# Encoder layer with gated convolution, latent attention, two feed-forwards and normalisation

A Trainium2 kernel in raw Bass, and a series of changes to it. Each change is traced through the code, then its result is given.

The kernel keeps 256 tokens resident in `resid` and runs a convolution module, a feed-forward block, latent attention and a second feed-forward block over them, each followed by additions into `resid`. Weights stream in groups through the four-slot ring `raw`; the scalar engine writes `w_hi`, the GpSimd or vector engine writes the remainder `w_lo`, and the tensor engine sums three products of high and low parts in `ps`. Norms split their work: the scalar engine handles token tile 0 and the vector engine token tile 1 of `ytmp`, which the tensor engine then transposes. Ordering between engines is by counting semaphores such as `group_used`, `out_added` and `conv_step`, whose thresholds are worked out from group and loop indices. On the vector engine, many dependent instructions are separated by waits on its own semaphores, among them `chain` through `link`.

## The inputs

The reference program's inputs, by name, type and shape:

~~~text
x: float32 [1, 256, 2048]
positions: int32 [1, 256]
attn_norm_g: float32 [2, 2048]
ffn_norm_g: float32 [2, 2048]
final_norm_g: float32 [2048]
conv_w_pw1: float32 [1, 2048, 4096]
conv_b_pw1: float32 [1, 4096]
conv_w_dw: float32 [1, 31, 2048]
conv_b_dw: float32 [1, 2048]
conv_ln_g: float32 [1, 2048]
conv_ln_b: float32 [1, 2048]
conv_w_pw2: float32 [1, 2048, 2048]
conv_b_pw2: float32 [1, 2048]
mla_w_dq: float32 [1, 2048, 512]
mla_q_norm_g: float32 [1, 512]
mla_w_uq: float32 [1, 512, 3072]
mla_w_dkv: float32 [1, 2048, 576]
mla_kv_norm_g: float32 [1, 512]
mla_w_ukv: float32 [1, 512, 4096]
mla_w_o: float32 [1, 2048, 2048]
swa_w_qkv: float32 [0, 2048, 2560]
swa_b_qkv: float32 [0, 2560]
swa_sinks: float32 [0, 32]
swa_w_o: float32 [0, 2048, 2048]
swa_b_o: float32 [0, 2048]
ffn_w_gate: float32 [2, 2048, 5632]
ffn_w_up: float32 [2, 2048, 5632]
ffn_w_down: float32 [2, 5632, 2048]
~~~

## The kernel

This version passes the check below. Parts that the changes do not touch are left out, as marked.

~~~python
from contextlib import ExitStack
from fractions import Fraction
import numpy as np
import concourse.bass as bass
from concourse import mybir
from concourse.alu_op_type import AluOpType as ALU
F32 = mybir.dt.float32
F32R = mybir.dt.float32r
I32 = mybir.dt.int32
ACT = mybir.ActivationFunctionType
AX = mybir.AxisListType
P = 128
D = 2048
S = 256
TT = S // P
KT = D // P
DFF = 5632
CH = 512
GK = 4
KG = KT // GK
RING = 4
EPS = 1e-6
TAPS = 31
HALO = TAPS - 1
CC = D // CH
CM = CH // P
HEADS = 16
NOPE = 128
ROPE = 64
VD = 128
LORA = 512
LT = LORA // P
QH = NOPE + ROPE
KVH = NOPE + VD
PAIRS = HEADS // 2
SM_SCALE = float(QH) ** -0.5
NEG = -1e30
FC = DFF // CH
G_PW1 = 0
G_PW2 = G_PW1 + 2 * CC * KG
G_FFN0 = G_PW2 + CC * KG
G_DQ = G_FFN0 + 3 * FC * KG
G_DKV = G_DQ + KG
G_KR = G_DKV + KG
G_ATT = G_KR + 1
G_WO = G_ATT + 2 * PAIRS
G_FFN1 = G_WO + CC * KG
G_END = G_FFN1 + 3 * FC * KG
POOL_LO = G_FFN0 + 3
R_ATTN, R_FFN, R_LNG, R_LNB, R_BDW, R_QN, R_KVN = 0, 32, 64, 80, 96, 112, 116
R_ALL = 120
PI = Fraction(314159265358979323846264338327950288419716939937510582097494, 10 ** 59)
TURN_BITS = 12
TURN_PIECES = 5
def turn_pieces():
    q = int((1 / (2 * PI)) * 2 ** (TURN_BITS * TURN_PIECES))
    out = []
    for j in range(TURN_PIECES):
        shift = TURN_BITS * (TURN_PIECES - 1 - j)
        out.append(float(((q >> shift) & (2 ** TURN_BITS - 1)) * 2.0 ** (shift - TURN_BITS * TURN_PIECES)))
    return out
def encoder(nc, x, positions, attn_norm_g, ffn_norm_g, final_norm_g, conv_w_pw1, conv_b_pw1, conv_w_dw,
            conv_b_dw, conv_ln_g, conv_ln_b, conv_w_pw2, conv_b_pw2, mla_w_dq, mla_q_norm_g, mla_w_uq,
            mla_w_dkv, mla_kv_norm_g, mla_w_ukv, mla_w_o, ffn_w_gate, ffn_w_up, ffn_w_down, inv_freq, out):
    ctx = ExitStack()
    with ctx:
        def sb(name, shape, dt=F32):
            return ctx.enter_context(nc.sbuf_tensor(name, shape, dt))
        def sem(name):
            return ctx.enter_context(nc.semaphore(name))
        resid = sb("resid", [P, TT, D])
        ytmp = sb("ytmp", [P, TT, D])
        x_hi = sb("x_hi", [P, KT, S], F32R)
        x_lo = sb("x_lo", [P, KT, S], F32R)
        raw = sb("raw", [P, RING, GK * CH])
        w_hi = sb("w_hi", [P, RING, GK * CH], F32R)
        w_lo = sb("w_lo", [P, RING, GK * CH], F32R)
        a_hi = sb("a_hi", [P, 2, LT, S], F32R)
        a_lo = sb("a_lo", [P, 2, LT, S], F32R)
        row_bc = sb("row_bc", [P, D])
        scratch = sb("scratch", [P, 3584])
        ident = sb("ident", [P, P])
        tap_col = sb("tap_col", [P, TAPS, KT])
        vec_col = sb("vec_col", [P, R_ALL])
        bias1_col = sb("bias1_col", [P, 2 * KT])
        mask = sb("mask", [P, 3 * P])
        cos2 = sb("cos2", [P, TT, ROPE])
        sin2 = sb("sin2", [P, TT, ROPE])
        pos_i = sb("pos_i", [P, TT], I32)
        pos_f = sb("pos_f", [P, TT])
        stat = sb("stat", [P, 2])
        rstd = sb("rstd", [P, 2])
        newton = sb("newton", [P, 2])
        bn = sb("bn", [P, TT, CC, 6])
        mv = sb("mv", [P, TT, 2])
        shift = sb("shift", [P, TT])
        nmax = sb("nmax", [P, 4])
        esum = sb("esum", [P, 4])
        erec = sb("erec", [P, 4])
        ps = ctx.enter_context(nc.psum_tensor("ps", [P, 8, 512], F32))
        conv_out = ytmp[:, :, :].rearrange("p t (m s) -> p (t m) s", s=S)
        vec_row = ytmp[0:R_ALL, 0, 0:P]
        bias1_row = ytmp[0:2 * KT, 0, P:2 * P]
        tap_row = ytmp[0:4 * TAPS, 0, 2 * P:6 * P].rearrange("p (q c) -> p q c", q=4)
        o = 0
        ang, a_top, a_low, frac, turns = [scratch[:, 64 * TT * n:64 * TT * n + 32 * TT].rearrange(
            "p (t f) -> p t f", t=TT) for n in range(5)]
        whole = scratch[:, 640:640 + 32 * TT].rearrange("p (t f) -> p t f", t=TT)
        freq = scratch[:, 768:768 + 32]
        vbuf = scratch[:, 0:CM * (S + HALO)].rearrange("p (m s) -> p m s", m=CM)
        o = CM * (S + HALO)
        acc = scratch[:, o:o + CM * S].rearrange("p (m s) -> p m s", m=CM)
        glu_sig = scratch[:, o + CM * S:o + 2 * CM * S].rearrange("p (m s) -> p m s", m=CM)
        taps = scratch[:, o + 2 * CM * S:o + 2 * CM * S + TAPS * CM].rearrange("p (w m) -> p w m", m=CM)
        z_buf, z_sig, z_act = [scratch[:, 1024 * n:1024 * n + 1024].rearrange("p (b f) -> p b f", b=2)
                               for n in range(3)]
# ... lines 117 to 131 left out
        def hi32(ap):
            return ap.bitcast(F32)
# ... lines 134 to 156 left out
        glu_done = sem("glu_done")
        conv_step = sem("conv_step")
        conv_tr = sem("conv_tr")
        z_done = sem("z_done")
        z_sig_done = sem("z_sig_done")
        z_act_done = sem("z_act_done")
        out_added = sem("out_added")
        ff_sig_done = sem("ff_sig_done")
        ff_h_done = sem("ff_h_done")
# ... lines 166 to 185 left out
        def val(n0, i=None, per=0):
            return n0 if i is None else i * per + n0
        def wait_lo(eng, g, i=None, per=0):
            if g < POOL_LO:
                eng.wait_ge(lo_pool, val(g + 1, i, per))
            else:
                eng.wait_ge(lo_dve, val(g - POOL_LO + 1, i, per))
        def norm_counts(n):
            return KT * n
# ... lines 195 to 197 left out
            def load(src, g, i=None, per=0, cols=CH, tiles=GK):
                slot = g % RING
                if g >= RING:
                    wait_lo(sp, g - RING, i, per)
                sp.dma_start(raw[:, slot, 0:tiles * cols].rearrange("p (k n) -> p k n", k=tiles),
                             src).then_inc(raw_in[slot], 16)
            def tile_rows(w, rows, cols):
                return w.rearrange("(k p) n -> p k n", p=P)[:, rows, cols]
# ... lines 206 to 209 left out
            def pw1_loads(c, i=None):
                base = 0 if i is None else i * CH
                for part, off in ((0, D), (1, 0)):
                    for j in range(KG):
                        load(tile_rows(w1, slice(GK * j, GK * j + GK), bass.ds(base + off + CH * c, CH)),
                             G_PW1 + 2 * KG * c + KG * part + j, i, 2 * KG)
# ... lines 216 to 218 left out
            def square_loads(w, g0):
                with sp.Fori(0, CC) as i:
                    for j in range(KG):
                        load(tile_rows(w, slice(GK * j, GK * j + GK), bass.ds(i * CH, CH)), g0 + j, i, KG)
# ... lines 223 to 231 left out
                def down(g, c, i=None, per=0):
                    base = 0 if i is None else i * CH
                    for n in range(CC):
                        load(wd[bass.ds(base + CH * c, CH), CH * n:CH * n + CH].rearrange("(k p) n -> p k n", p=P),
                             g + n, i, per)
# ... lines 237 to 265 left out
        def _(pool):
# ... lines 267 to 274 left out
            def lo(g, i=None, per=0):
                pool.wait_ge(hi_done, val(g + 1, i, per))
                pool.tensor_tensor(w_lo[:, g % RING, :], raw[:, g % RING, :], hi32(w_hi[:, g % RING, :]),
                                   ALU.subtract).then_inc(lo_pool, 1)
# ... lines 279 to 283 left out
            for t in range(TT):
                pool.tensor_tensor(resid[:, t, :], resid[:, t, :], row_bc[:, :], ALU.add).then_inc(out_added, 1)
            with pool.Fori(0, G_PW2 // RING) as i:
                for g in range(RING):
# ... lines 288 to 299 left out
        def _(act):
            def rows(v):
                return v.rearrange("(t p) -> t p", p=P)
# ... lines 303 to 314 left out
            def hi(g, i=None, per=0):
                slot = g % RING
                act.wait_ge(raw_in[slot], val(16 * (g // RING + 1), i, 16 * per // RING))
                if g >= RING:
                    act.wait_ge(group_used, val(g - RING + 1, i, per))
                act.activation(w_hi[:, slot, :], raw[:, slot, :], ACT.Copy).then_inc(hi_done, 1)
            def norm(n, nth, gain):
                if nth == 0:
                    act.wait_ge(x_in, 16 * TT)
                    act.wait_ge(vec_done, 3)
                else:
                    act.wait_ge(out_added, ADDED[n])
                act.activation(ytmp[:, 0, :], resid[:, 0, :], ACT.Square, accum_out=stat[:, 0:1]).then_inc(sq_act, 1)
                act.wait_ge(rstd_ready, RSTD[n])
                act.activation(ytmp[:, 0, :], resid[:, 0, :], ACT.Copy, scale=rstd[:, 0:1]).then_inc(y_act, 1)
                for k in range(KT):
                    if k % 2 == 0:
                        act.wait_ge(x_tr, XT[n] + k // 2 + 1)
                    act.activation(x_hi[:, k, :], ps[:, k // 2, S * (k % 2):S * (k % 2) + S], ACT.Copy,
                                   scale=vec_col[:, gain + k:gain + k + 1]).then_inc(xhi_done, 1)
# ... lines 335 to 339 left out
            def gate_sigmoid(c, i=None):
# ... lines 341 to 343 left out
                if i is not None:
                    act.wait_ge(glu_done, val(CM + 1, i, CM + 1))
                for m in range(CM):
                    col = CM * c + KT + m if i is None else i * CM + CM * c + KT + m
                    act.activation(glu_sig[:, m, :], ps[:, m // 2, S * (m % 2):S * (m % 2) + S], ACT.Sigmoid,
                                   bias=bias1_col[:, bass.ds(col, 1)]).then_inc(glu_sig_done, 1)
# ... lines 350 to 364 left out
            def square(g0, have4=False):
                if have4:
                    for j in range(3):
                        hi(g0 + 4 + j)
                    with act.Fori(0, CC - 1) as i:
                        for j in range(KG):
                            hi(g0 + 7 + j, i, KG)
                else:
                    with act.Fori(0, CC) as i:
                        for j in range(KG):
                            hi(g0 + 3 + j, i, KG)
            square(G_PW2, have4=True)
            def ffn(l, g0):
                hi(g0 + 3)
                def gate_sig(i=None):
                    for t in range(TT):
                        act.wait_ge(group_used, val(g0 + (KG if i is None else 3 * KG), i, 3 * KG))
                        act.activation(ff_sig[:, t, :], ps[:, t, :], ACT.Sigmoid).then_inc(ff_sig_done, 1)
                def hidden(c0, i=None):
                    for b in range(2):
                        act.wait_ge(ff_tr, val(2 * (FC * l + c0) + b + 1, i, 2))
                        act.activation(a_hi[:, 0, 2 * b:2 * b + 2, :].rearrange("p k s -> p (k s)"), ps[:, 4 + b, :],
                                       ACT.Copy).then_inc(ahi_done, 1)
                for j in range(4, 8):
                    hi(g0 + j)
                gate_sig()
                for j in range(8, 12):
                    hi(g0 + j)
                with act.Fori(0, FC - 1) as i:
                    for j in range(12, 15):
                        hi(g0 + j, i, 12)
                    hidden(0, i)
                    for t in range(TT):
                        act.wait_ge(group_used, val(g0 + 12, i, 12))
                        act.activation(ff_sig[:, t, :], ps[:, t, :], ACT.Sigmoid).then_inc(ff_sig_done, 1)
                    for j in range(15, 24):
                        hi(g0 + j, i, 12)
                hidden(FC - 1)
                for j in range(3):
                    if g0 + 3 * KG * FC + j < G_END:
                        hi(g0 + 3 * KG * FC + j)
# ... lines 406 to 410 left out
            def latent(which, bank, gain):
                dst = c_q if which == 0 else c_kv
                act.activation(dst[:, 0, :], ps[:, bank, :], ACT.Square, accum_out=stat[:, 0:1]).then_inc(sq_act, 1)
                act.wait_ge(rstd_ready, 5 + which)
                act.activation(dst[:, 0, :], ps[:, bank, :], ACT.Copy, scale=rstd[:, 0:1]).then_inc(y_act, 1)
# ... lines 416 to 455 left out
                                       accum_out=esum[:, 2 * a + q:2 * a + q + 1]).then_inc(exp_done, 1)
            pair_project(G_ATT, 0)
            pair_exp(0)
            with act.Fori(0, (PAIRS - 2) // 2) as i:
                for u in range(2):
                    pair_project(G_ATT + 2 + 2 * u, 1 + u, i)
                    pair_out(u, i)
                    pair_exp(1 + u, i)
            pair_project(G_ATT + 2 * (PAIRS - 1), PAIRS - 1)
            pair_out(PAIRS - 2)
            pair_exp(PAIRS - 1)
            pair_out(PAIRS - 1)
            square(G_WO)
            norm(5, 3, R_FFN + KT)
            ffn(1, G_FFN1)
            act.wait_ge(out_added, TT)
            act.dma_start(row_bc[:, :], final_norm_g.rearrange("(a d) -> a d", a=1).to_broadcast([P, D])).then_inc(final_g_in, 16)
            act.wait_ge(out_added, ADDED[6])
            act.activation(ytmp[:, 0, :], resid[:, 0, :], ACT.Square, accum_out=stat[:, 0:1]).then_inc(sq_act, 1)
        @block.vector
        def _(dve):
            links = [0]
            def link(ins):
                links[0] += 1
                ins.then_inc(chain, 1)
                dve.wait_ge(chain, links[0])
            def lo(g, i=None, per=0):
                dve.wait_ge(hi_done, val(g + 1, i, per))
                dve.tensor_tensor(w_lo[:, g % RING, :], raw[:, g % RING, :], hi32(w_hi[:, g % RING, :]),
                                  ALU.subtract).then_inc(lo_dve, 1)
            def inv_sqrt():
                link(dve.tensor_scalar(newton[:, :].bitcast(I32), stat[:, :].bitcast(I32), 1, None, ALU.logical_shift_right))
                link(dve.tensor_scalar(rstd[:, :].bitcast(I32), newton[:, :].bitcast(I32), -1.0, float(0x5F3759DF),
                                       ALU.mult, ALU.add))
                for step in range(4):
                    link(dve.tensor_tensor(newton[:, :], rstd[:, :], rstd[:, :], ALU.mult))
                    link(dve.tensor_tensor(newton[:, :], newton[:, :], stat[:, :], ALU.mult))
                    link(dve.tensor_scalar(newton[:, :], newton[:, :], -0.5, 1.5, ALU.mult, ALU.add))
                    last = dve.tensor_tensor(rstd[:, :], rstd[:, :], newton[:, :], ALU.mult)
                    if step < 3:
                        link(last)
                return last
            def mean_square(n, width):
                dve.wait_ge(sq_act, n)
                link(dve.tensor_scalar(stat[:, :], stat[:, :], 1.0 / width, EPS, ALU.mult, ALU.add))
            def norm(n, nth, gain):
                if nth:
                    dve.wait_ge(out_added, ADDED[n])
                link(dve.tensor_tensor_reduce(out=ytmp[:, 1, :], in0=resid[:, 1, :], in1=resid[:, 1, :], scale=1.0,
                                              scalar=0.0, op0=ALU.mult, op1=ALU.add, accum_out=stat[:, 1:2]))
                mean_square(SQ[n], D)
                inv_sqrt().then_inc(rstd_ready, 1)
                dve.wait_ge(rstd_ready, RSTD[n])
                dve.tensor_scalar(ytmp[:, 1, :], resid[:, 1, :], rstd[:, 1:2], None, ALU.mult).then_inc(y_dve, 1)
                for k in range(KT):
                    if k % 2 == 0:
                        dve.wait_ge(xhi_done, norm_counts(n) + k + 2)
                    dve.scalar_tensor_tensor(x_lo[:, k, :], ps[:, k // 2, S * (k % 2):S * (k % 2) + S],
                                             vec_col[:, gain + k:gain + k + 1], hi32(x_hi[:, k, :]),
                                             ALU.mult, ALU.subtract).then_inc(xlo_done, 1)
            dve.wait_ge(vec_t, 1)
            dve.tensor_copy(vec_col[:, :], ps[:, 0, 0:R_ALL]).then_inc(vec_done, 1)
            dve.tensor_copy(bias1_col[:, :], ps[:, 0, P:P + 2 * KT]).then_inc(vec_done, 1)
            dve.tensor_copy(tap_col[:, :, :].rearrange("p w t -> p (w t)"), ps[:, 1, 0:TAPS * KT]).then_inc(vec_done, 1)
            dve.wait_ge(x_in, 16 * TT)
            dve.wait_ge(vec_done, 3)
            norm(0, 0, R_ATTN)
            link(dve.tensor_copy(pos_f[:, :], pos_i[:, :]))
            for t in range(TT):
                link(dve.tensor_scalar(ang[:, t, :], freq, pos_f[:, t:t + 1], None, ALU.mult))
            link(dve.tensor_scalar(a_top.bitcast(I32), ang.bitcast(I32), -4096, None, ALU.bitwise_and))
            link(dve.tensor_tensor(a_low, ang, a_top, ALU.subtract))
            link(dve.memset(turns, 0.0))
            for piece in reversed(turn_pieces()):
                for part in (a_low, a_top):
                    link(dve.tensor_scalar(whole.bitcast(I32), part, piece, None, ALU.mult))
                    link(dve.scalar_tensor_tensor(frac, part, piece, whole.bitcast(I32), ALU.mult, ALU.subtract))
                    link(dve.tensor_tensor(turns, turns, frac, ALU.add))
            magic = 1.5 * 2.0 ** 23
            for quarter, dst in ((0.25, cos2), (0.0, sin2)):
                link(dve.tensor_scalar(frac, turns, quarter, None, ALU.add))
                link(dve.tensor_scalar(whole, frac, magic, magic, ALU.add, ALU.subtract))
                link(dve.tensor_tensor(frac, frac, whole, ALU.subtract))
                link(dve.tensor_scalar(frac, frac, float(2 * PI), None, ALU.mult))
                for half in range(2):
                    dve.tensor_scalar(dst[:, :, 32 * half:32 * half + 32], frac, 3.1415925, -3.1415925,
                                      ALU.min, ALU.max).then_inc(turn_ready, 1)
                dve.wait_ge(turn_ready, 2 if dst is cos2 else 4)
            dve.memset(vbuf[:, :, 0:HALO], 0.0).then_inc(conv_step, 1)
            with dve.Fori(0, CC) as c:
                dve.wait_ge(conv_step, val(1, c, CM * TAPS))
                dve.tensor_copy(taps, tap_col[:, :, bass.ds(c * CM, CM)]).then_inc(glu_done, 1)
                for m in range(CM):
                    if m == 0:
                        dve.wait_ge(group_used, val(G_PW1 + 2 * KG, c, 2 * KG))
                    dve.wait_ge(glu_sig_done, val(m + 1, c, CM))
                    dve.scalar_tensor_tensor(vbuf[:, m, HALO:], ps[:, 2 + m // 2, S * (m % 2):S * (m % 2) + S],
                                             bias1_col[:, bass.ds(c * CM + m, 1)], glu_sig[:, m, :],
                                             ALU.add, ALU.mult).then_inc(glu_done, 1)
                for w in range(TAPS):
                    for m in range(CM):
                        n = CM * w + m
                        if w == 0:
                            dve.wait_ge(glu_done, val(m + 2, c, CM + 1))
                            dve.tensor_scalar(acc[:, m, :], vbuf[:, m, 0:S], taps[:, 0, m:m + 1],
                                              vec_col[:, bass.ds(c * CM + R_BDW + m, 1)],
                                              ALU.mult, ALU.add).then_inc(conv_step, 1)
                            continue
                        dve.wait_ge(conv_step, val(n - CM + 2, c, CM * TAPS))
                        dst = acc[:, m, :] if w < TAPS - 1 else \
                            conv_out[:, bass.ds(c * CM + m, 1), :].rearrange("p k s -> p (k s)")
                        dve.scalar_tensor_tensor(dst, vbuf[:, m, w:w + S], taps[:, w, m:m + 1], acc[:, m, :],
                                                 ALU.mult, ALU.add).then_inc(conv_step, 1)
            for c in range(CC):
                for t in range(TT):
                    dve.wait_ge(conv_tr, TT * c + t + 1)
                    last = dve.bn_stats(bn[:, t, c, :], ps[:, TT * c + t, :])
            link(last)
            for t in range(TT):
                link(dve.bn_aggr(mv[:, t, :], bn[:, t, :, :].rearrange("p c s -> p (c s)")))
            link(dve.tensor_scalar(stat[:, :], mv[:, :, 1], EPS, None, ALU.add))
            link(inv_sqrt())
            dve.scalar_tensor_tensor(shift[:, :], mv[:, :, 0], -1.0, rstd[:, :], ALU.mult, ALU.mult).then_inc(rstd_ready, 1)
            for c in range(CC):
                dve.tensor_scalar(ytmp[:, 1, CH * c:CH * c + CH], ps[:, TT * c + 1, :], mv[:, 1, 0:1], rstd[:, 1:2],
                                  ALU.subtract, ALU.mult).then_inc(y_dve, 1)
            for b in range(KT // 2):
                dve.wait_ge(x_tr, XT[1] + b + 1)
                if b >= 2:
                    dve.wait_ge(z_act_done, b - 1)
                for kk in range(2):
                    k = 2 * b + kk
                    dve.tensor_scalar(z_buf[:, b % 2, S * kk:S * kk + S], ps[:, b, S * kk:S * kk + S],
                                      vec_col[:, R_LNG + k:R_LNG + k + 1], vec_col[:, R_LNB + k:R_LNB + k + 1],
                                      ALU.mult, ALU.add).then_inc(z_done, 1)
                dve.wait_ge(z_sig_done, b + 1)
                if b >= 2:
                    dve.wait_ge(xlo_done, norm_counts(1) + 2 * b - 2)
                dve.tensor_tensor(z_act[:, b % 2, :], z_buf[:, b % 2, :], z_sig[:, b % 2, :],
                                  ALU.mult).then_inc(z_act_done, 1)
            def square(g0, split=True):
                with dve.Fori(0, CC // 2) as i:
                    for n in range(2):
                        for j in range(KG if split else 0):
                            lo(g0 + 3 + KG * n + j, i, 2 * KG)
                        for t in range(TT):
                            dve.wait_ge(group_used, val(g0 + KG * n + KG, i, 2 * KG))
                            cols = bass.ds(i * (2 * CH) + CH * n, CH)
                            dve.tensor_tensor(resid[:, t, cols], resid[:, t, cols], ps[:, 2 * n + t, :],
                                              ALU.add).then_inc(out_added, 1)
            dve.wait_ge(out_added, TT)
            square(G_PW2, split=False)
            def ffn(l, g0, added):
                def hidden(c0, i=None):
                    for b in range(2):
                        dve.wait_ge(ahi_done, val(AHI[l] + 2 * c0 + b + 1, i, 2))
                        dve.tensor_tensor(a_lo[:, 0, 2 * b:2 * b + 2, :].rearrange("p k s -> p (k s)"), ps[:, 4 + b, :],
                                          hi32(a_hi[:, 0, 2 * b:2 * b + 2, :]).rearrange("p k s -> p (k s)"),
                                          ALU.subtract).then_inc(alo_done, 1)
                def gate_mul(c0, i=None):
                    for t in range(TT):
                        dve.wait_ge(ff_sig_done, val(2 * (FC * l + c0) + t + 1, i, 2))
                        dve.tensor_tensor(ff_h[:, t, :], ps[:, t, :], ff_sig[:, t, :], ALU.mult).then_inc(ff_h_done, 1)
                def up_mul(c0, used, i=None):
                    for t in range(TT):
                        dve.wait_ge(group_used, val(used, i, 12))
                        dve.wait_ge(ff_h_done, val(4 * (FC * l + c0) + t + 1, i, 4))
                        dve.tensor_tensor(ff_h[:, t, :], ff_h[:, t, :], ps[:, 2 + t, :], ALU.mult).then_inc(ff_h_done, 1)
                def add(n, used, i=None):
                    for t in range(TT):
                        dve.wait_ge(group_used, val(used, i, 12))
                        cols = slice(CH * n, CH * n + CH)
                        dve.tensor_tensor(resid[:, t, cols], resid[:, t, cols], ps[:, 4 + (2 * n + t) % 4, :],
                                          ALU.add).then_inc(out_added, 1)
                lo(g0 + 3)
                for j in range(4, 8):
                    lo(g0 + j)
                gate_mul(0)
                for j in range(8, 11):
                    lo(g0 + j)
                up_mul(0, g0 + 8)
                lo(g0 + 11)
                with dve.Fori(0, FC - 1) as i:
                    for j in range(12, 15):
                        lo(g0 + j, i, 12)
                    hidden(0, i)
                    gate_mul(1, i)
                    for j in range(15, 19):
                        lo(g0 + j, i, 12)
                    up_mul(1, g0 + 16, i)
                    lo(g0 + 19, i, 12)
                    for n in range(CC):
                        lo(g0 + 20 + n, i, 12)
                        add(n, g0 + 17 + n, i)
                hidden(FC - 1)
                end = g0 + 3 * KG * FC
                for n in range(CC):
                    if n < 3 and end + n < G_END:
                        lo(end + n)
                    add(n, end - KG + n + 1)
# ... lines 656 to 683 left out
            def rope_a4(n):
                return rope_a[:, 0:TT * n * ROPE].rearrange("p (t h r) -> p t h r", t=TT, h=n)
            def rope_b4(n):
                return rope_b[:, 0:TT * n * ROPE].rearrange("p (t h r) -> p t h r", t=TT, h=n)
            def table(tab, n):
                return tab[:, :, :].rearrange("p t (h r) -> p t h r", h=1).to_broadcast([P, TT, n, ROPE])
# ... lines 690 to 719 left out
            def pair_out(h, i=None):
                for a in range(2):
                    dve.wait_ge(xhi_done, val(norm_counts(4) + 2 * h + a + 1, i, 4))
                    dst, high = (x_lo[:, 2 * h + a, :], x_hi[:, 2 * h + a, :]) if i is None else \
                        (x_lo[:, bass.ds(i * 4 + 2 * h + a, 1), :].rearrange("p k s -> p (k s)"),
                         x_hi[:, bass.ds(i * 4 + 2 * h + a, 1), :].rearrange("p k s -> p (k s)"))
                    dve.tensor_tensor(dst, ps[:, 6 + a, 0:S], hi32(high), ALU.subtract).then_inc(xlo_done, 1)
            def pair_keys(g, h, i=None):
                dve.wait_ge(group_used, val(g + 2, i, 4))
                dve.tensor_copy(v_sb.rearrange("p t f -> p (t f)"), ps[:, 3, :]).then_inc(v_done, 1)
                dve.wait_ge(qr_tr, val(h + 1, i, 2))
                dve.tensor_copy(qrT, ps[:, 1, S:2 * S]).then_inc(qr_done, 1)
            def pair_softmax(h, i=None):
                for a in range(2):
                    dve.wait_ge(scored, val(2 * h + a + 1, i, 4))
                    dve.scalar_tensor_tensor(prob[:, a, :], ps[:, 4 + a, 0:3 * P], SM_SCALE, mask[:, :],
                                             ALU.mult, ALU.add).then_inc(prob_done, 1)
                    for q, (lo_, hi_) in enumerate(((0, P), (P, 3 * P))):
                        dve.wait_ge(prob_done, val(7 * h + a + 1, i, 14))
                        dve.tensor_reduce(nmax[:, 2 * a + q:2 * a + q + 1], prob[:, a, lo_:hi_], AX.X, ALU.max,
                                          negate=True).then_inc(max_done, 1)
                dve.wait_ge(exp_done, val(4 * h + 4, i, 8))
                dve.reciprocal(erec[:, :], esum[:, :]).then_inc(prob_done, 1)
                dve.wait_ge(prob_done, val(7 * h + 3, i, 14))
                for a in range(2):
                    for q, (lo_, hi_) in enumerate(((0, P), (P, 3 * P))):
                        dve.tensor_scalar(prob[:, a, lo_:hi_], prob[:, a, lo_:hi_], erec[:, 2 * a + q:2 * a + q + 1],
                                          None, ALU.mult).then_inc(prob_done, 1)
            pair_project(G_ATT, 0)
            pair_keys(G_ATT, 0)
            pair_softmax(0)
            with dve.Fori(0, (PAIRS - 2) // 2) as i:
                for u in range(2):
                    g = G_ATT + 2 + 2 * u
                    pair_project(g, 1 + u, i)
                    pair_out(u, i)
                    pair_keys(g, 1 + u, i)
                    pair_softmax(1 + u, i)
            g = G_ATT + 2 * (PAIRS - 1)
            pair_project(g, PAIRS - 1)
            pair_out(PAIRS - 2)
            pair_keys(g, PAIRS - 1)
            pair_softmax(PAIRS - 1)
            pair_out(PAIRS - 1)
            square(G_WO)
            norm(5, 3, R_FFN + KT)
            ffn(1, G_FFN1, 0)
            dve.wait_ge(out_added, ADDED[6])
            link(dve.tensor_tensor_reduce(out=ytmp[:, 1, :], in0=resid[:, 1, :], in1=resid[:, 1, :], scale=1.0,
                                          scalar=0.0, op0=ALU.mult, op1=ALU.add, accum_out=stat[:, 1:2]))
            mean_square(7, D)
            link(inv_sqrt())
            dve.wait_ge(final_g_in, 16)
            for t in range(TT):
                dve.scalar_tensor_tensor(ytmp[:, t, :], resid[:, t, :], rstd[:, t:t + 1], row_bc[:, :],
                                         ALU.mult, ALU.mult).then_inc(y_dve, 1)
        @block.tensor
        def _(pe):
            def w_rows(tensor, slot, cols=CH):
                return tensor[:, slot, 0:(GK * CH // cols) * cols].rearrange("p (k n) -> p k n", n=cols)
            def product(dst, pairs, first, last, skip=False):
                for n, (lhsT, rhs) in enumerate(pairs):
                    ins = pe.matmul(dst, lhsT, rhs, start=first and n == 0, stop=last and n == len(pairs) - 1,
                                    skip_group_check=skip)
                return ins
            def three(a_h, a_l, b_h, b_l):
                return [(a_h, b_h), (a_h, b_l), (a_l, b_h)]
            def token_group(g, i, per, j, banks, xh, xl, kt0, n_groups, waits=None):
                wait_lo(pe, g, i, per)
                slot = g % RING
                wh, wl = w_rows(w_hi, slot), w_rows(w_lo, slot)
                for kk in range(GK):
                    for t in range(TT):
                        k = kt0 + kk
                        ins = product(ps[:, banks[t], :],
                                      three(xh[:, k, P * t:P * t + P], xl[:, k, P * t:P * t + P], wh[:, kk, :], wl[:, kk, :]),
                                      j == 0 and kk == 0, j == n_groups - 1 and kk == GK - 1)
                ins.then_inc(group_used, 1)
            def transposes(n):
                for b in range(KT // 2):
                    for kk in range(2):
                        for t in range(TT):
                            ins = pe.transpose(ps[:, b, S * kk + P * t:S * kk + P * t + P],
                                               ytmp[:, t, P * (2 * b + kk):P * (2 * b + kk) + P], ident[:, :])
                    ins.then_inc(x_tr, 1)
            pe.wait_ge(small_in, 16 * 11)
            pe.wait_ge(consts, 2)
            pe.transpose(ps[:, 0, 0:R_ALL], vec_row, ident[0:R_ALL, 0:R_ALL])
            pe.transpose(ps[:, 0, P:P + 2 * KT], bias1_row, ident[0:2 * KT, 0:2 * KT])
            for q in range(4):
                ins = pe.transpose(ps[:, 1, 4 * TAPS * q:4 * TAPS * q + 4 * TAPS], tap_row[:, q, :],
                                   ident[0:4 * TAPS, 0:4 * TAPS])
            ins.then_inc(vec_t, 1)
            pe.wait_ge(y_act, 1)
            pe.wait_ge(y_dve, 1)
            transposes(0)
            def channel_group(g, i, j, bank0, first):
                wait_lo(pe, g, i, 2 * KG)
                slot = g % RING
                wh, wl = w_rows(w_hi, slot), w_rows(w_lo, slot)
                if first:
                    pe.wait_ge(xlo_done, GK * (j + 1))
                for kk in range(GK):
                    k = GK * j + kk
                    for m in range(CM):
                        cols = slice(P * m, P * m + P)
                        ins = product(ps[:, bank0 + m // 2, S * (m % 2):S * (m % 2) + S],
                                      [(wh[:, kk, cols], x_hi[:, k, :]), (wh[:, kk, cols], x_lo[:, k, :]),
                                       (wl[:, kk, cols], x_hi[:, k, :])],
                                      j == 0 and kk == 0 and m % 2 == 0, j == KG - 1 and kk == GK - 1, skip=True)
                ins.then_inc(group_used, 1)
            def channel_chunk(c, i=None):
                for j in range(KG):
                    if i is not None and j == 0:
                        pe.wait_ge(glu_sig_done, val(CM, i, CM))
                    channel_group(G_PW1 + 2 * KG * c + j, i, j, 0, i is None)
                for j in range(KG):
                    if i is not None and j == 0:
                        pe.wait_ge(glu_done, val(CM + 1, i, CM + 1))
                    channel_group(G_PW1 + 2 * KG * c + KG + j, i, j, 2, False)
            channel_chunk(0)
            with pe.Fori(0, CC - 1) as i:
                channel_chunk(1, i)
            pe.wait_ge(glu_done, (CM + 1) * CC)
            for c in range(CC):
                pe.wait_ge(conv_step, CM * TAPS * (c + 1) + 1)
                for t in range(TT):
                    for m in range(CM):
                        ins = pe.transpose(ps[:, TT * c + t, P * m:P * m + P],
                                           conv_out[:, CM * c + m, P * t:P * t + P], ident[:, :])
                    ins.then_inc(conv_tr, 1)
            pe.wait_ge(y_act, 1 + CC)
            pe.wait_ge(y_dve, 1 + CC)
            transposes(1)
            def square(g0, x_count, added):
                with pe.Fori(0, CC // 2) as i:
                    for n in range(2):
                        for j in range(KG):
                            pe.wait_ge(xlo_done, x_count + GK * (j + 1))
                            if j == 0:
                                pe.wait_ge(out_added, val(added - 1 + n, i, 2 * TT))
                            token_group(g0 + KG * n + j, i, 2 * KG, j, (2 * n, 2 * n + 1), x_hi, x_lo, GK * j, KG)
            square(G_PW2, norm_counts(1), TT)
            def ffn(l, g0, x_count, added):
                def half(g, c0, i, part):
                    for j in range(KG):
                        if i is None and part == 0:
                            pe.wait_ge(xlo_done, x_count + GK * (j + 1))
                        token_group(g + j, i, 12, j, (2 * part, 2 * part + 1), x_hi, x_lo, GK * j, KG)
                def hidden(c0, i=None):
                    pe.wait_ge(ff_h_done, val(4 * (FC * l + c0) + 4, i, 4))
                    for b in range(2):
                        pe.wait_ge(out_added, val(added + TT * CC * (c0 - 1) + 5 + b, i, TT * CC))
                        for kk in range(2):
                            for t in range(TT):
                                m = 2 * b + kk
                                ins = pe.transpose(ps[:, 4 + b, S * kk + P * t:S * kk + P * t + P],
                                                   ff_h[:, t, P * m:P * m + P], ident[:, :])
                        ins.then_inc(ff_tr, 1)
                def down(g, c0, i=None):
                    pe.wait_ge(alo_done, val(AHI[l] + 2 * c0 + 2, i, 2))
                    for n in range(CC):
                        wait_lo(pe, g + n, i, 12)
                        slot = (g + n) % RING
                        wh, wl = w_rows(w_hi, slot), w_rows(w_lo, slot)
                        for t in range(TT):
                            block_no = 2 * n + t
                            if block_no >= 2:
                                pe.wait_ge(out_added, val(added + TT * CC * c0 + block_no - 3, i, TT * CC))
                            for kk in range(LT):
                                ins = product(ps[:, 4 + block_no % 4, :],
                                              three(a_hi[:, 0, kk, P * t:P * t + P], a_lo[:, 0, kk, P * t:P * t + P],
                                                    wh[:, kk, :], wl[:, kk, :]), kk == 0, kk == LT - 1)
                        ins.then_inc(group_used, 1)
                half(g0, 0, None, 0)
                half(g0 + KG, 0, None, 1)
                with pe.Fori(0, FC - 1) as i:
                    pe.wait_ge(ff_h_done, val(4 * FC * l + 4, i, 4))
                    half(g0 + 8, 0, i, 0)
                    hidden(0, i)
                    half(g0 + 12, 0, i, 1)
                    down(g0 + 16, 0, i)
                hidden(FC - 1)
                down(g0 + 3 * KG * FC - KG, FC - 1)
            pe.wait_ge(y_act, 2 + CC)
            pe.wait_ge(y_dve, 2 + CC)
            transposes(2)
            ffn(0, G_FFN0, norm_counts(2), ADDED[2])
            pe.wait_ge(y_act, 3 + CC)
            pe.wait_ge(y_dve, 3 + CC)
# ... lines 910 to 954 left out
                        def both(w):
                            return w[:, k, :].rearrange("p (a n) -> p a n", a=2)[:, :, NOPE:QH]
# ... lines 957 to 974 left out
                        def values(w):
                            return w[:, k, :].rearrange("p (a n) -> p a n", a=2)[:, :, NOPE:KVH]
# ... lines 977 to 1012 left out
            KEYS = (slice(0, P), slice(P, 2 * P), slice(2 * P, 3 * P))
# ... lines 1014 to 1023 left out
            pair_out(PAIRS - 1)
            square(G_WO, norm_counts(4), ADDED[3])
            pe.wait_ge(y_act, 6 + CC)
            pe.wait_ge(y_dve, 6 + CC)
            transposes(5)
            ffn(1, G_FFN1, norm_counts(5), ADDED[5])
ADDED = {2: TT + TT * CC, 3: TT + TT * CC * (1 + FC), 5: TT + TT * CC * (2 + FC), 6: TT + TT * CC * (2 + 2 * FC)}
XT = {0: 0, 1: KT // 2, 2: KT, 3: 3 * KT // 2, 5: 2 * KT}
RSTD = {0: 1, 2: 3, 3: 4, 5: 7}
SQ = {0: 1, 2: 2, 3: 3, 5: 6}
AHI = {0: 0, 1: 2 * FC + 2 * LT}
_INS = ['x', 'positions', 'attn_norm_g', 'ffn_norm_g', 'final_norm_g', 'conv_w_pw1', 'conv_b_pw1', 'conv_w_dw',
        'conv_b_dw', 'conv_ln_g', 'conv_ln_b', 'conv_w_pw2', 'conv_b_pw2', 'mla_w_dq', 'mla_q_norm_g', 'mla_w_uq',
        'mla_w_dkv', 'mla_kv_norm_g', 'mla_w_ukv', 'mla_w_o', 'ffn_w_gate', 'ffn_w_up', 'ffn_w_down']
def kernel(**inputs):
    import concourse.bacc as _bacc
    from concourse.bass_utils import run_bass_kernel_spmd as _run
    nc = _bacc.Bacc("TRN2", target_bir_lowering=False, num_devices=1)
    arrays, args = {}, []
# ... lines 1043 to 1046 left out
    for name, a in named:
        arrays[f"in_{name}_dram"] = a
        args.append(nc.dram_tensor(f"in_{name}_dram", a.shape, mybir.dt.from_np(a.dtype), kind="ExternalInput").ap())
    args.append(nc.dram_tensor("out_0_dram", (1, S, D), F32, kind="ExternalOutput").ap())
# ... lines 1051 to 1054 left out
~~~

## The check

Each version is built for the chip and then run in the instruction-level simulator with its race detector on. The run must end, and the outputs must be finite and agree with the reference within bounds. A version can fail by a data race (a PSUM bank conflict among them), a semaphore race, a deadlock, NaN or inf, wrong values, a read of memory that it has not written, or a refusal by the build. The simulator fills memory that was never written with NaN and refuses most reads of bytes that still belong to an earlier tile.

## Change 1, to the kernel above

This one passes the check and is taken as given; later changes start from it.

~~~diff
--- before.py
+++ after.py
@@ -1,5 +1,4 @@
 from contextlib import ExitStack
-from fractions import Fraction
 import numpy as np
 import concourse.bass as bass
 from concourse import mybir
@@ -49,11 +48,12 @@
 POOL_LO = G_FFN0 + 3
 R_ATTN, R_FFN, R_LNG, R_LNB, R_BDW, R_QN, R_KVN = 0, 32, 64, 80, 96, 112, 116
 R_ALL = 120
-PI = Fraction(314159265358979323846264338327950288419716939937510582097494, 10 ** 59)
+PI_DIGITS = 314159265358979323846264338327950288419716939937510582097494
+TWO_PI = 2 * PI_DIGITS / 10 ** 59
 TURN_BITS = 12
 TURN_PIECES = 5
 def turn_pieces():
-    q = int((1 / (2 * PI)) * 2 ** (TURN_BITS * TURN_PIECES))
+    q = 10 ** 59 * 2 ** (TURN_BITS * TURN_PIECES) // (2 * PI_DIGITS)
     out = []
     for j in range(TURN_PIECES):
         shift = TURN_BITS * (TURN_PIECES - 1 - j)
@@ -536,7 +536,7 @@
                 link(dve.tensor_scalar(frac, turns, quarter, None, ALU.add))
                 link(dve.tensor_scalar(whole, frac, magic, magic, ALU.add, ALU.subtract))
                 link(dve.tensor_tensor(frac, frac, whole, ALU.subtract))
-                link(dve.tensor_scalar(frac, frac, float(2 * PI), None, ALU.mult))
+                link(dve.tensor_scalar(frac, frac, TWO_PI, None, ALU.mult))
                 for half in range(2):
                     dve.tensor_scalar(dst[:, :, 32 * half:32 * half + 32], frac, 3.1415925, -3.1415925,
                                       ALU.min, ALU.max).then_inc(turn_ready, 1)
~~~

## Change 2, on top of change 1

~~~diff
--- before.py
+++ after.py
@@ -764,7 +764,6 @@
             square(G_WO)
             norm(5, 3, R_FFN + KT)
             ffn(1, G_FFN1, 0)
-            dve.wait_ge(out_added, ADDED[6])
             link(dve.tensor_tensor_reduce(out=ytmp[:, 1, :], in0=resid[:, 1, :], in1=resid[:, 1, :], scale=1.0,
                                           scalar=0.0, op0=ALU.mult, op1=ALU.add, accum_out=stat[:, 1:2]))
             mean_square(7, D)
~~~

The change removes the vector engine's wait on `out_added` for `ADDED[6]` between `ffn(1, G_FFN1, 0)` and the final sum of squares. Two things are to be checked: whether the last `add` writes to `resid[:, 1, :]` have landed before `tensor_tensor_reduce` reads them, and whether the final `scalar_tensor_tensor` reads of `resid` are ordered after every `add` through `sq_act` and `chain`.

The last chunk issues eight `add` instructions, `n` from 0 to 3 and `t` from 0 to 1. Those of `n` = 3 wait for `group_used` 353. The tensor engine raises that count after its own wait `added + TT * CC * c0 + block_no - 3`, at block 7 equal to 106 + 80 + 4 = 190. That proves four adds of the chunk, through `n` = 1. The adds of `t` = 1 into columns 1024:1536 and 1536:2048 are awaited by nothing when `tensor_tensor_reduce` reads `resid[:, 1, :]`. The last of them stands directly in front of the reduce, and the Trainium skill's VectorE page says that the drain does not make a same-engine read after write safe. The read races, first with the `n` = 2 columns.

The scalar engine still waits for `ADDED[6]`, 194 = 2 + 8 + 88 + 8 + 88, before its final `Square`, and `mean_square(7, D)` waits for that. The final `scalar_tensor_tensor` reads are ordered, but this wait comes after the reduce and cannot order it.

Verdict: it fails with a data race.

Result: the version failed with a data race.

~~~text
RaceCondition: Single-core race (core 0)
READ(resid) without proper synchronization with prior op WRITE(resid) which is DVE instruction #1614, but this READ is only synchronized with DVE instructions through #1612.
Prior Instruction I-3388 : DVE TensorTensor wait:S[group_used]>=352 out=[dt.float32@resid_set+3072:[[4096, 128], [1, 512]]] in=[dt.float32@resid_set+3072:[[4096, 128], [1, 512]], dt.float32@ps_set+2560:[[4096, 128], [1, 512]]] op=AluOpType.add  update:S[out_added]++1
[cut]
~~~

## Change 3, on top of change 1

~~~diff
--- before.py
+++ after.py
@@ -842,7 +842,7 @@
                 channel_chunk(1, i)
             pe.wait_ge(glu_done, (CM + 1) * CC)
             for c in range(CC):
-                pe.wait_ge(conv_step, CM * TAPS * (c + 1) + 1)
+                pe.wait_ge(conv_step, CM * TAPS * (c + 1))
                 for t in range(TT):
                     for m in range(CM):
                         ins = pe.transpose(ps[:, TT * c + t, P * m:P * m + P],
~~~

The change lowers by one the `conv_step` count that the tensor engine awaits before it transposes each chunk of `conv_out`. Two things are to be checked: whether the last tap's write to `conv_out` in the final chunk has completed before its transpose reads it, and whether the `glu_done` wait above the loop already orders the earlier chunks' `conv_out` writes before their transposes.

`conv_step` gets one increment from the memset of `vbuf`, then `CM * TAPS` = 4 · 31 = 124 from each chunk's taps. After chunk 3 the total is 1 + 496 = 497. The changed wait for `c` = 3 asks for 496, which is the memset and 495 taps. The tap left out is `w` = 30, `m` = 3, whose destination is `conv_out[:, 15, :]`, held in `ytmp`. The tensor engine's transpose for `c` = 3, `t` = 0, `m` = 3 reads `conv_out[:, 15, 0:128]`. These are two different engines, and the only semaphore between that write and that read is one count short.

Above the loop, `pe.wait_ge(glu_done, (CM + 1) * CC)` asks for 20, five per chunk. The five of chunk 3 are issued after `dve.wait_ge(conv_step, val(1, c, CM * TAPS))`, there 1 + 372 = 373, so every tap of chunks 0 to 2 has completed. Their transposes are ordered despite the lower count. Chunk 3 has no such cover, and its last tile is read in a race with its write.

Verdict: it fails with a data race.

Result: the version failed with a data race.

~~~text
RaceCondition: Single-core race (core 0)
READ(ytmp) without proper synchronization with prior op WRITE(ytmp) which is DVE instruction #606, but this READ is only synchronized with DVE instructions through #605.
Prior Instruction I-2260 : DVE TensorScalarPtr out=[dt.float32@ytmp_set:R[DVE_tmp_2258][[4096, 128], [1, 256]]] in=[dt.float32@scratch_set+888:[[3584, 128], [1, 256]], dt.float32@scratch_set+3315:[[3584, 128], [1, 1]], dt.float32@scratch_set+1912:[[3584, 128], [1, 256]]] op0=AluOpType.mult reverse0=False op1=AluOpType.add reverse1=False apply_transpose=False is_tensor_scalar_addr=False is_scalar_tensor_tensor=True is_tensor_tensor_scan=False negate_second_output=False  update:S[conv_step]++1
[cut]
~~~

## Change 4, on top of change 1

~~~diff
--- before.py
+++ after.py
@@ -499,8 +499,6 @@
                 dve.wait_ge(sq_act, n)
                 link(dve.tensor_scalar(stat[:, :], stat[:, :], 1.0 / width, EPS, ALU.mult, ALU.add))
             def norm(n, nth, gain):
-                if nth:
-                    dve.wait_ge(out_added, ADDED[n])
                 link(dve.tensor_tensor_reduce(out=ytmp[:, 1, :], in0=resid[:, 1, :], in1=resid[:, 1, :], scale=1.0,
                                               scalar=0.0, op0=ALU.mult, op1=ALU.add, accum_out=stat[:, 1:2]))
                 mean_square(SQ[n], D)
~~~

The change removes from the vector engine's `norm` the wait on `out_added` for `ADDED[n]` that preceded its sum of squares. Two things are to be checked: whether the preceding `out_added` writes to `resid[:, 1, :]` have landed before `tensor_tensor_reduce` reads them, and whether all earlier readers of `ytmp[:, 1, :]` have finished before `tensor_tensor_reduce` overwrites it.

`square` adds into `resid[:, t, cols]` with `cols` starting at 1024 · `i` + 512 · `n`. Its last adds wait for `group_used`, and the tensor engine raised that after `pe.wait_ge(out_added, val(added - 1 + n, i, 2 * TT))`, for `i` = 1, `n` = 1 equal to `added` + 4. With `added` = `TT`, as in `square(G_PW2)`, that is 6: only the four adds of `i` = 0 are proven. There the adds of `i` = 1, `t` = 1, columns 1024:1536 and 1536:2048, stay open. The race is met first where norm 2 follows `square(G_PW2)`, in a call among the lines left out. In the printed pair `square(G_WO)` and `norm(5, 3, R_FFN + KT)`, which runs the same code, `tensor_tensor_reduce` then reads all of `resid[:, 1, :]` with no wait between, directly behind the add to 1536:2048. The Trainium skill's VectorE page denies that the drain protects such a read, so this is a race on `resid`.

Readers of `ytmp[:, 1, :]` include `transposes(n)`. Inside each `norm` the vector engine waits for `xhi_done` up to `norm_counts(n)` + 16, and the scalar engine raises that only after `x_tr` reaches `XT[n]` + 8. For `transposes(1)` the vector engine itself waits for `x_tr` up to `XT[1]` + 8. Those reads are finished before a later overwrite.

Verdict: it fails with a data race.

Result: the version failed with a data race.

~~~text
RaceCondition: Single-core race (core 0)
READ(resid) without proper synchronization with prior op WRITE(resid) which is DVE instruction #670, but this READ is only synchronized with DVE instructions through #668.
Prior Instruction I-2398 : DVE TensorTensor out=[dt.float32@resid_set:R[DVE_tmp_2403][[4096, 128], [1, 512]]] in=[dt.float32@resid_set:R[DVE_tmp_2403][[4096, 128], [1, 512]], dt.float32@ps_set+512:[[4096, 128], [1, 512]]] op=AluOpType.add  update:S[out_added]++1
[cut]
~~~

## Change 5, on top of change 1

~~~diff
--- before.py
+++ after.py
@@ -561,7 +561,7 @@
                                               vec_col[:, bass.ds(c * CM + R_BDW + m, 1)],
                                               ALU.mult, ALU.add).then_inc(conv_step, 1)
                             continue
-                        dve.wait_ge(conv_step, val(n - CM + 2, c, CM * TAPS))
+                        dve.wait_ge(conv_step, val(n - CM + 1, c, CM * TAPS))
                         dst = acc[:, m, :] if w < TAPS - 1 else \
                             conv_out[:, bass.ds(c * CM + m, 1), :].rearrange("p k s -> p (k s)")
                         dve.scalar_tensor_tensor(dst, vbuf[:, m, w:w + S], taps[:, w, m:m + 1], acc[:, m, :],
~~~

The change lowers by one the `conv_step` count that the vector engine awaits before each convolution tap after the first. Two things are to be checked: whether the awaited count covers the previous tap's write to the same `acc[:, m, :]`, given the increment from the `vbuf` memset, and whether the first tap of the next chunk overwrites `acc` only after the last taps have read it.

The memset of `vbuf` raises `conv_step` to 1, and tap number `n` = 4 · `w` + `m` of chunk `c` raises it to `n` + 2 + 124 · `c`. The earlier tap on the same `acc[:, m, :]` is number `n` - 4, so its completion shows as `n` - `CM` + 2. The changed wait stops at `n` - `CM` + 1, one tap too early. In chunk 0 at `w` = 1, `m` = 0 it asks for 1, which the memset alone supplies. The `glu_done` waits passed by then cover the gate products, not the tap at `w` = 0 that wrote `acc[:, 0, :]`. The read of `acc` in `scratch` has no semaphore behind it.

At the head of the next chunk, `dve.wait_ge(conv_step, val(1, c, CM * TAPS))` asks for 1 + 124 · `c`, every tap so far, so the first tap overwrites `acc` after its last readers.

On the chip three taps stand between write and read, and the Trainium skill's VectorE page lists one intervening op as removing the stale read. The race detector demands the wait, and there the version breaks.

Verdict: it fails with a data race.

Result: the version failed with a data race.

~~~text
RaceCondition: Single-core race (core 0)
READ(scratch) without proper synchronization with prior op WRITE(scratch) which is DVE instruction #96, but this READ is only synchronized with DVE instructions through #95.
Prior Instruction I-1720 : DVE TensorScalarPtr out=[dt.float32@scratch_set+1144:[[3584, 128], [1, 256]]] in=[dt.float32@scratch_set:[[3584, 128], [1, 256]], dt.float32@scratch_set+3192:[[3584, 128], [1, 1]], dt.float32@vec_col_set:R[DVE_tmp_1725][[120, 128], [1, 1]]] op0=AluOpType.mult reverse0=False op1=AluOpType.add reverse1=False apply_transpose=False is_tensor_scalar_addr=False is_scalar_tensor_tensor=False is_tensor_tensor_scan=False negate_second_output=False  update:S[conv_step]++1
[cut]
~~~
